# A change to a kernel

A Trainium2 kernel in raw Bass. Each change is traced through the code before it is run; then its result is given, and at the end why.

## The inputs

From the reference program:

~~~python
D_MODEL = 2048
BATCH = 1
SEQ = 256
DEPTH = 2
HEAD_DIM = 64
A_Q_HEADS = D_MODEL // (2 * HEAD_DIM)
A_KV_HEADS = 2
A_WINDOW = 128
B_HEADS = D_MODEL // (2 * HEAD_DIM)
C_HEADS = D_MODEL // HEAD_DIM
C_PAIRS = ((128, 1), (512, 4), (2048, 16))
BLOCK = 128
D_FF = ((8 * D_MODEL // 3 + 255) // 256) * 256
N_EVEN = (DEPTH + 1) // 2
N_ODD = DEPTH // 2
EVEN_IN = (A_Q_HEADS + 2 * A_KV_HEADS + 3 * B_HEADS) * HEAD_DIM
EVEN_OUT = (A_Q_HEADS + B_HEADS) * HEAD_DIM
ODD_IN = 3 * C_HEADS * HEAD_DIM
ODD_OUT = C_HEADS * HEAD_DIM
RMS_EPS = 1e-6
kernel_name = 'hybrid_swa_sink_stickbreak_dilated'
_drawn_inputs = setup_inputs
def setup_inputs(seed: int = 0) -> dict:
    key = jax.random.key(seed)
    ks = jax.random.split(key, 15)
    def normal(k, shape, scale):
        return jax.random.normal(k, shape, jnp.float32) * scale
    out_scale = (2.0 * DEPTH) ** -0.5
    return {
        'x': normal(ks[0], (BATCH, SEQ, D_MODEL), 1.0),
        'attn_norm': 1.0 + normal(ks[1], (DEPTH, D_MODEL), 0.1),
        'ffn_norm': 1.0 + normal(ks[2], (DEPTH, D_MODEL), 0.1),
        'even_w_in': normal(ks[3], (N_EVEN, D_MODEL, EVEN_IN), D_MODEL ** -0.5),
        'even_q_norm': 1.0 + normal(ks[4], (N_EVEN, HEAD_DIM), 0.1),
        'even_k_norm': 1.0 + normal(ks[5], (N_EVEN, HEAD_DIM), 0.1),
        'even_sinks': normal(ks[6], (N_EVEN, A_Q_HEADS), 0.5),
        'even_w_out': normal(ks[7], (N_EVEN, EVEN_OUT, D_MODEL), EVEN_OUT ** -0.5 * out_scale),
        'odd_w_in': normal(ks[8], (N_ODD, D_MODEL, ODD_IN), D_MODEL ** -0.5),
        'odd_q_norm': 1.0 + normal(ks[9], (N_ODD, HEAD_DIM), 0.1),
        'odd_k_norm': 1.0 + normal(ks[10], (N_ODD, HEAD_DIM), 0.1),
        'odd_w_out': normal(ks[11], (N_ODD, ODD_OUT, D_MODEL), ODD_OUT ** -0.5 * out_scale),
        'ffn_w_gate': normal(ks[12], (DEPTH, D_MODEL, D_FF), D_MODEL ** -0.5),
        'ffn_w_up': normal(ks[13], (DEPTH, D_MODEL, D_FF), D_MODEL ** -0.5),
        'ffn_w_down': normal(ks[14], (DEPTH, D_FF, D_MODEL), D_FF ** -0.5 * out_scale),
    }
def setup_inputs(seed=0):
    import zlib
    import numpy as np
    out = dict(_drawn_inputs(seed))
    spreads = {}
    factors = {'even_q_norm': 6.21,
     'even_k_norm': 5.646,
     'even_sinks': 23.683,
     'odd_q_norm': 4.162,
     'odd_k_norm': 4.096}
    for name, (base, spread) in spreads.items():
        noise = np.random.default_rng([zlib.crc32(name.encode()), seed]).standard_normal(out[name].shape)
        drawn = base * np.exp(spread * noise) if base else spread * noise
        out[name] = __import__('jax').numpy.asarray(drawn.astype(out[name].dtype))
    for name, factor in factors.items():
        out[name] = (out[name] * factor).astype(out[name].dtype)
    return out
~~~

## The kernel

This version passes the check below. Parts that the changes do not touch are left out, as marked.

~~~python
from contextlib import ExitStack, contextmanager
import numpy as np
import concourse.bass as bass
from concourse import mybir
F32 = mybir.dt.float32
F32R = mybir.dt.float32r
U16 = mybir.dt.uint16
ALU = mybir.AluOpType
ACT = mybir.ActivationFunctionType
AX_X = mybir.AxisListType.X
P = 128
HD = 64
GROUP = 8
NB = 512
CHUNK = 4 * NB
HALF = CHUNK // 2
RAW = 4
SPLIT = 4
AHEAD = 3
EPS = 1e-6
NEG = -1e30
PLAIN_Q, PLAIN_K = -1, -2
S384 = 3 * P
PAIRS = GROUP // 2
FOUR = (0, 1, 2, 3)
GROUPS_A = ((4, 7, 10, 13, 16, 19, 22, 25, 28, 31, 34, 37), (0, 1, 2, 3, None, 4, 5, 6, 7), 3)
FIRST_B = ((39, 42, 45, 48, 51, 54), FOUR, 2)
SLOTS24 = ((1, 5, 9, 13, 17, 21), FOUR, 2)
MERGE = 6
TURN_A = (8, 10, 11, 13, 16, 17, 19, 20)
TURN24 = (7, 9, 11, 13)
class Count:
    def __init__(self):
        self.c, self.per, self.i = 0, 0, None
    def past(self, n):
        return self.i is not None or self.c >= n
    def value(self, more=0, unit=1):
        at = (self.c + more) * unit
        return at if self.i is None else self.i * (self.per * unit) + at
    def slot(self, ring, more=0):
        assert self.per % ring == 0
        return (self.c + more) % ring
    def turn(self, ring, more=0, plus=0, unit=1):
        at = ((self.c + more) // ring + plus) * unit
        return at if self.i is None else self.i * (self.per // ring * unit) + at
class Counts:
    def __init__(self):
        self.half = Count()
        self.chunk = Count()
        self.x = Count()
        self.xT = Count()
        self.rms = Count()
        self.norm = Count()
        self.qkT = Count()
        self.pair = Count()
        self.hT = Count()
        self.kt = Count()
        self.sets = [Count(), Count()]
    @contextmanager
    def loop(self, eng, rounds, sets=(0, 0), **per):
        known = {"half": self.half, "chunk": self.chunk, "norm": self.norm, "qkT": self.qkT, "pair": self.pair,
                 "hT": self.hT, "kt": self.kt}
        every = [(v, per.get(k, 0)) for k, v in known.items()] + list(zip(self.sets, sets))
        start = [v.c for v, _ in every]
        with eng.Fori(0, rounds) as i:
            for v, k in every:
                v.i, v.per = (i, k) if k else (None, 0)
            yield i
            for (v, k), c in zip(every, start):
                assert v.c == c + k, (v.c, c, k)
                v.i, v.c, v.per = None, c + rounds * k, 0
def steps_at(slots, k, kind):
    at, pairs, lag = slots
    visit, later = [], []
    for i, t in enumerate(at):
        qk, mid, pv = (pairs[v] if 0 <= v < len(pairs) else None for v in (i, i - 1, i - lag))
        gone = sum(v is not None for v in pairs[:max(i - lag, 0)])
        if t == k:
            if kind == "stick":
                visit = [("mid", mid, gone), ("pv", pv, gone), ("qk", qk, gone), ("hi", pv, gone)]
            else:
                visit = [("pv", pv, gone), ("hi", pv, gone), ("qk", qk, gone)]
        if t + 1 == k:
            later += [("scale", qk, gone), ("lo", pv, gone)]
        if t + MERGE == k and kind == "soft":
            later += [("merge", qk, gone)]
    return [step for step in visit + later if step[1] is not None]
def make_constants(n_a, n_c):
    q = np.arange(P)[:, None]
    k = np.arange(P)[None, :]
    dist = np.concatenate([q - k, q + P - k, q - k], 1)
    in_a = (dist >= 0) & (dist < 128)
    count = (((dist >= 0) & (dist <= 128)).astype(int) + ((dist >= 0) & (dist % 4 == 0))
             + ((dist >= 0) & (dist % 16 == 0)))
    c_mask = np.where(count > 0, np.log(np.maximum(count, 1)), NEG)
    keep = np.concatenate([k > q, np.ones((P, P)), k > q], 1)
    parts = {
        "minus_dist": -np.maximum(dist, 0.0),
        "a_mask": np.where(in_a, 0.0, NEG),
        "b_keep": keep,
        "b_mask": np.where(keep > 0, 0.0, NEG),
        "ident": np.eye(P),
        "tri": np.where(q >= k, -1.0, 0.0),
        "ones": np.full((P, P), -1.0),
        "slopes": np.tile(np.concatenate([2.0 ** (-8.0 * np.arange(1, n_a + 1) / n_a),
                                          2.0 ** (-8.0 * np.arange(1, n_c + 1) / n_c)]), (P, 1)),
        "half": np.full((P, 16), -0.5),
    }
    return np.concatenate([v.astype(np.float32) for v in parts.values()], 1), \
        {n: v.shape[1] for n, v in parts.items()}, c_mask.astype(np.float32)
def decoder_kernel(nc, widths, x_in, attn_norm, ffn_norm, even_w_in, even_q_norm, even_k_norm, even_sinks,
                   even_w_out, odd_w_in, odd_q_norm, odd_k_norm, odd_w_out, w_gate, w_up, w_down,
                   consts, c_mask_in, out):
    _, SEQ, D = x_in.shape
    FF = w_gate.shape[2]
    MT = SEQ // P
    KT = D // P
    JB = D // NB
    FB = FF // NB
    FK = FF // P
    NA = even_sinks.shape[1]
    NC = D // HD
    CG = NC // GROUP
    assert MT == 2 and KT == 16 and JB == 4 and NA == 2 * GROUP and FF % NB == 0
    AQ, AK = NA * HD, 2 * HD
    OFF, at = {}, 0
# ... lines 127 to 129 left out
    BIG = ("minus_dist", "a_mask", "b_keep", "b_mask", "tri", "ones")
    CONSTS = len(widths) - 1 - len(BIG) + 8 + 1
    HALVES = 4 + 8 * 8 + 2 * 4 * 8 + 3 * CG * 8 + 2 * (2 * FB * 8 + FK * 2)
    BQ = AQ + 2 * AK
    with ExitStack() as ctx:
        def sb(name, shape, dt, stack=ctx):
            return stack.enter_context(nc.sbuf_tensor(name, shape, dt))
        def sem(name):
            return ctx.enter_context(nc.semaphore(name))
# ... lines 139 to 158 left out
        qT = sb("qT", [P, 4, SEQ], F32)
# ... lines 160 to 165 left out
        p_wordsT = sb("p_wordsT", [P, 2, 2, 2, S384], U16)
# ... lines 167 to 181 left out
        acc = [ctx.enter_context(nc.psum_tensor(f"acc{i}", [P, NB], F32)) for i in range(4)]
        work_all = ctx.enter_context(nc.psum_tensor("work", [P, 4, NB], F32))
        work = [work_all[:, i, :] for i in range(4)]
# ... lines 185 to 202 left out
        msq_ready = sem("msq_ready")
        rstd_ready = sem("rstd_ready")
        hsum_ready = sem("hsum_ready")
        hrstd_ready = sem("hrstd_ready")
        normed = sem("normed")
        qkT_done = sem("qkT_done")
        qkT_ready = sem("qkT_ready")
        s_done = sem("s_done")
        s_ready = sem("s_ready")
        p_made = sem("p_made")
        mid_done = sem("mid_done")
        pt_ready = sem("pt_ready")
        log_ready = sem("log_ready")
        mid_ready = sem("mid_ready")
        o_done = sem("o_done")
        ohi_ready = sem("ohi_ready")
        oT_ready = sem("oT_ready")
        words_ready = sem("words_ready")
        p_split = sem("p_split")
        p_turned = [sem(f"p_turned{i}") for i in range(2)]
        wordsT_loaded = sem("wordsT_loaded")
        hT_ready = sem("hT_ready")
        shi_ready = sem("shi_ready")
        slo_ready = sem("slo_ready")
        abs_ready = sem("abs_ready")
# ... lines 228 to 231 left out
        dist_added = sem("dist_added")
# ... lines 233 to 240 left out
        def xT_banks(j, pair):
            return (work[0:2], work[2:4], acc[0:2])[j % 2 if pair is None else pair]
        def heads_view(t):
            return t.rearrange("p m (h d) -> p (m h) d", d=HD)
        k_dup = k_nat[:, 0, :].rearrange("p (m n) -> p m n", m=MT)
        def score_banks(j, kind):
            b0 = 0 if kind == "soft" else 2 * (j % 2)
            return work_all[:, b0:b0 + 2, 0:S384]
        def out_banks(j, kind):
            b0 = 2 if kind == "soft" else 2 * (j % 2)
            return work_all[:, b0:b0 + 2, S384:NB]
        def both(t):
            return t.unsqueeze(1).broadcast_to([P, 2, S384])
        def taken_out(eng, n):
            for free, taken in zip(acc_free, n.sets):
                if taken.past(1):
                    eng.wait_ge(free, taken.value())
        def walk(eng, e):
            n = Counts()
            e.n = n
            norm_a = e.norm_a
            def half(**what):
                e.half(**what)
                n.half.c += 1
            def evacuate(dst, acc_set):
                e.evacuate(dst, acc_set)
                n.sets[acc_set].c += 1
            def xT(gain, j, needs=None, pair=None):
                e.xT(gain, j, needs, pair)
                n.xT.c += 1
            def norm_b(t):
                e.norm_b(t)
                n.norm.c += 1
            def qkT(src, dst, gain):
                e.qkT(src, dst, gain)
                n.qkT.c += 1
            def attend(slots, k, kind, kt0, layer_c=None, kv=None):
                for what, j, gone in steps_at(slots, k, kind):
                    e.attend(what, j, gone, kind, kt0, layer_c, kv)
                if k == slots[0][-1] + 1:
                    n.pair.c += sum(v is not None for v in slots[1])
            def block(acc_set, src=(xT_hi, xT_lo), extra=None, first=False, added=None):
                x0 = n.xT.c // JB * JB if n.xT.c % JB else n.xT.c - JB
                for k in range(8):
                    half(src=src, kts=(2 * k, 2 * k + 1), acc_set=acc_set, start=k == 0, stop=k == 7,
                         needs=(xT_ready, x0 + k // 2 + 1) if first else None, added=added)
                    if extra:
                        extra(k)
            def residual(banks):
                e.residual(banks)
                n.x.c += 1
            def down_residual(j, behind=0):
                e.down_residual(j, behind)
                n.x.c += 1
            def rms(step):
                if 0 <= step < JB:
                    e.squares(step)
                if step == JB:
                    e.rms()
                    n.rms.c += 1
# ... lines 301 to 326 left out
                def with_gate(k):
                    if k == 1:
                        xT(2 + layer, 3, x0)
                    rms(k - 2)
# ... lines 331 to 336 left out
                def hidden(j, k):
                    if k == 1:
                        e.hidden_words()
                    if k == 3:
                        e.hidden_turn()
                    if k == 7:
                        e.hidden(j)
                        n.hT.c += 1
                def ff_block(j, extra=None):
                    block(0, extra=lambda k: hidden(j, k))
                    e.gate(0)
                    n.sets[0].c += 1
                    block(1, extra=extra)
                    e.up(1)
                    n.sets[1].c += 1
                def stage(kt, slot):
                    e.stage(kt, slot)
                    n.kt.c += 1
# ... lines 355 to 357 left out
                def rows(at, tiles=4, start=False):
                    for t in range(tiles):
                        half(down=0, stage=t, start=start and t == 0)
                        if start:
                            hidden(FB - 1, 2 * t)
                        stage(at + t + 1, (t + 1) % 4)
                        half(down=1, stage=t, start=start and t == 0)
                        if start:
                            hidden(FB - 1, 2 * t + 1)
# ... lines 367 to 397 left out
            def with_a_queries(k):
                rms(k + 1)
                if k == 3:
                    e.evacuate_kv(1)
                    n.sets[1].c += 1
                if k == 4:
                    norm_a(k_dup)
                if k == 6:
                    norm_b(k_dup)
            block(0, extra=with_a_queries)
            evacuate(q_nat, 0)
            def layer0(t):
                if t == 0:
                    norm_a(q_nat)
                if t == 2:
                    norm_b(q_nat)
                if t == 3:
                    qkT(k_dup, kT, 1)
                    qkT(q_nat, qT, 0)
                attend(GROUPS_A, t, "soft", 0, 0, 0)
                if t == 9:
                    norm_a(q_nat)
                if t == 11:
                    norm_b(q_nat)
                if t == 16:
                    qkT(q_nat, qT, 0)
                if t == 17:
                    evacuate(q_nat, 0)
                if t == 38:
                    evacuate(v_nat, 0)
                    qkT(q_nat, qT, PLAIN_Q)
                    qkT(k_nat, kT, PLAIN_K)
                attend(FIRST_B, t, "stick", 8)
            block(1, extra=layer0)
            evacuate(q_nat, 1)
            block(0, extra=lambda k: layer0(8 + k))
            block(1, extra=lambda k: layer0(16 + k))
# ... lines 435 to 445 left out
            def with_queries(k):
                if k == 0:
                    down_residual(3, 1)
                if k == 1:
                    xT(1, 2, x0, pair=1)
                if k == 3:
                    xT(1, 3, x0 + 1, pair=0)
                rms(k - 2)
# ... lines 454 to 463 left out
                def at(t):
                    attend(SLOTS24, t, "soft", g * 4, slope0)
                    if t in (11, 19):
                        norm_a(q_nat if t == 11 else k_nat)
                    if t in (14, 22):
                        norm_b(q_nat if t == 14 else k_nat)
                    if t == 21:
                        qkT(q_nat, qT, 2)
# ... lines 472 to 482 left out
        def nothing(*args, **named):
            return None
        class Steps:
            def __init__(self, begin=nothing, first_split=nothing, half=nothing, evacuate=nothing,
                         evacuate_kv=nothing, xT=nothing, norm_a=nothing, norm_b=nothing, qkT=nothing,
                         attend=nothing, partial=nothing, residual=nothing, down_residual=nothing,
                         squares=nothing, rms=nothing, gate=nothing, up=nothing, hidden_words=nothing,
                         hidden_turn=nothing, hidden=nothing, stage=nothing):
                self.n, self.begin, self.first_split = None, begin, first_split
                self.half, self.evacuate, self.evacuate_kv, self.xT = half, evacuate, evacuate_kv, xT
                self.norm_a, self.norm_b, self.qkT, self.attend = norm_a, norm_b, qkT, attend
                self.partial, self.residual, self.down_residual = partial, residual, down_residual
                self.squares, self.rms = squares, rms
                self.gate, self.up, self.hidden, self.stage = gate, up, hidden, stage
                self.hidden_words, self.hidden_turn = hidden_words, hidden_turn
        block = ctx.enter_context(nc.Block())
        @block.sync
        def _(sp):
            n = Counts()
            def chunk(src, tiles=None):
                if n.chunk.past(RAW):
                    sp.wait_ge(lo_ready, n.chunk.value(1 - RAW, unit=2))
                s = n.chunk.slot(RAW)
                dst = raw[:, s, :]
                if tiles:
                    dst = dst.rearrange("p (t n) -> p t n", t=tiles)
                sp.dma_start(dst, src).then_inc(raw_loaded[s], 16)
                n.chunk.c += 1
            def columns(w, cols, which=range(KT // 4), turn=()):
                wv = w.rearrange("(c t p) n -> c p t n", t=4, p=P)
                for k in which:
                    chunk(wv[k][:, :, cols], 4)
                    if k in turn:
                        turn_weights()
            turned = Count()
            def turn_weights():
                turned.c += 1
                b = (turned.c - 1) % 2
                sp.wait_ge(p_split, turned.c)
                if turned.c > 2:
                    sp.wait_ge(pt_ready, turned.c - 2 + (NA // 2 if turned.c - 2 > NA // 2 else 0))
                sp.dma_start_transpose(p_wordsT[:, b, :, :, :].rearrange("p w h (k q) -> p (w h k) q", q=P),
                                       p_words[:, b, :, :, :].rearrange("p w h k -> p (w h k)")
                                       ).then_inc(p_turned[b], 16)
            def within(turns, first):
                return [t - first for t in turns if first <= t < first + 4]
            def out_projection(w, turns=()):
                for which in (range(3), [3]):
                    for j in range(JB):
                        first = 3 * j if len(which) == 3 else 12 + j
                        columns(w, slice(j * NB, (j + 1) * NB), which,
                                [k for i, k in enumerate(which) if first + i in turns])
            def feed_forward(layer):
                with n.loop(sp, FB, chunk=8) as j:
                    columns(w_gate[layer], bass.ds(j * NB, NB))
                    columns(w_up[layer], bass.ds(j * NB, NB))
                with n.loop(sp, FK // 4 - 1, chunk=4) as j:
                    for t in range(4):
                        chunk(w_down[layer][bass.ds(j * (4 * P) + t * P, P), :])
                for t in (FK - 4, FK - 3):
                    chunk(w_down[layer][t * P:(t + 1) * P, :])
                rest = w_down[layer][(FK - 2) * P:, :].rearrange("(t p) n -> p t n", p=P)
                for b in range(2):
                    chunk(rest[:, :, b * HALF:(b + 1) * HALF], 2)
            kv = even_w_in[0].rearrange("(c t p) n -> c p t n", t=8, p=P)
            for j in range(JB):
# ... lines 549 to 551 left out
                if j == 0:
                    sp.dma_start(ident[:, :], consts[:, OFF["ident"]:OFF["ident"] + P]).then_inc(gain_loaded, 16)
                if j in (0, JB - 1):
                    chunk(kv[j // 2][:, :, AQ:AQ + 2 * AK], 8)
            columns(even_w_in[0], slice(0, NB), range(2))
            for name in BIG:
                sp.dma_start(c[name][:, :], consts[:, OFF[name]:OFF[name] + widths[name]]).then_inc(big_loaded, 16)
            columns(even_w_in[0], slice(0, NB), range(2, KT // 4))
            for i, first in enumerate([NB] + [BQ + t * AQ + g * NB for g in range(2) for t in range(3)]):
                columns(even_w_in[0], slice(first, first + NB), turn=within(TURN_A, 4 * i))
            out_projection(even_w_out[0])
            feed_forward(0)
            sp.wait_ge(s_ready, 2 * PAIRS)
            sp.dma_start(c["a_mask"][:, :], c_mask_in).then_inc(mask_loaded, 16)
            for g in range(CG):
                turns = [t for t in TURN24 if t < 12 and g >= 1] + [t - 12 for t in TURN24 if t >= 12 and g >= 2]
# ... lines 568 to 571 left out
            for j in range(JB):
                for m in range(MT):
                    sp.wait_ge(result_ready, j * MT + m + 1)
                    sp.dma_start(out[0, m * P:(m + 1) * P, j * NB:(j + 1) * NB],
                                 x[:, m, j * NB:(j + 1) * NB]).then_inc(stored, 16)
            sp.wait_ge(stored, 16 * JB * MT)
        @block.gpsimd
        def _(pool):
            def begin():
                for name in widths:
                    if name not in BIG and name != "ident":
                        pool.dma_start(c[name][:, :],
                                       consts[:, OFF[name]:OFF[name] + widths[name]]).then_inc(const_loaded, 16)
                for col, g in enumerate((even_q_norm, even_k_norm, odd_q_norm, odd_k_norm)):
                    for r in range(2):
                        pool.dma_start(qk_gain[r * HD:(r + 1) * HD, col:col + 1],
                                       g.rearrange("a d -> d a")).then_inc(const_loaded, 16)
                pool.dma_start(sinks[:, :], even_sinks[0:1, :].broadcast_to([P, NA])).then_inc(const_loaded, 16)
                pool.wait_ge(const_loaded, 16 * CONSTS)
            def rms():
                pool.wait_ge(msq_ready, e.n.rms.value(1))
                pool.tensor_tensor(rstd[:, :], msq[:, :], c["half"][:, 0:MT], ALU.pow).then_inc(rstd_ready, 1)
            def norm_b(t):
                pool.wait_ge(hsum_ready, e.n.norm.value(1))
                w = GROUP if t is k_dup else MT * GROUP
                pool.tensor_tensor(hrstd[:, 0:w], hsum[:, 0:w], c["half"][:, 0:w], ALU.pow).then_inc(hrstd_ready, 1)
            e = Steps(begin=begin, rms=rms, norm_b=norm_b)
            walk(pool, e)
        @block.scalar
        def _(act):
            def split(more):
                n = e.n
                if n.half.i is None and n.half.c + more >= HALVES:
                    return
                s, r = n.half.slot(SPLIT, more), n.half.slot(2 * RAW, more)
                act.wait_ge(raw_loaded[r // 2], n.half.turn(2 * RAW, more, plus=1, unit=16))
                if n.half.i is not None or n.half.c + more >= SPLIT:
                    act.wait_ge(half_used, n.half.value(more + 1 - SPLIT))
                act.activation(w_hi[:, s, :], raw[:, r // 2, (r % 2) * HALF:(r % 2 + 1) * HALF],
                               ACT.Copy).then_inc(hi_ready, 1)
            def begin():
                for r, g in ((0, attn_norm), (2 * KT, ffn_norm)):
                    act.dma_start(s_buf[r:r + 2 * KT, 0, 0:P],
                                  g.rearrange("l (t p) -> (l t) p", p=P)).then_inc(gain_loaded, 16)
                act.preload_act_table_set("natural_log_exp_and_others")
                act.wait_ge(gainT_done, 1)
                act.activation(gains[:, :], work[3][:, 0:4 * KT], ACT.Copy).then_inc(gains_ready, 1)
                act.wait_ge(gains_ready, 1)
            def evacuate(dst, acc_set):
                n = e.n
                act.wait_ge(half_used, n.half.value())
                act.wait_ge(rstd_ready, n.rms.value())
                if dst is v_nat:
                    act.wait_ge(o_done, n.pair.value())
                elif n.qkT.past(1):
                    act.wait_ge(qkT_done, n.qkT.value())
                for m in range(MT):
                    last = act.activation(dst[:, m, :], acc[2 * acc_set + m][:, :], ACT.Copy, scale=rstd[:, m:m + 1])
                last.then_inc(acc_free[acc_set], 1)
            def evacuate_kv(acc_set):
                act.wait_ge(half_used, e.n.half.value())
                act.wait_ge(rstd_ready, 1)
                for m in range(MT):
                    for g in range(2):
                        for r in range(2):
                            act.activation(k_dup[:, m, (2 * g + r) * HD:(2 * g + r + 1) * HD],
                                           acc[2 * acc_set + m][:, g * HD:(g + 1) * HD], ACT.Copy,
                                           scale=rstd[:, m:m + 1])
                    last = act.activation(v_nat[:, m, 0:AK], acc[2 * acc_set + m][:, AK:2 * AK], ACT.Copy,
                                          scale=rstd[:, m:m + 1])
                last.then_inc(acc_free[acc_set], 1)
            def xT_high(gain, j, needs, pair):
                act.wait_ge(xT_done, e.n.xT.value(1))
                for t in range(4):
                    kt = 4 * j + t
                    last = act.activation(xT_hi[:, kt, :],
                                          xT_banks(j, pair)[t // 2][:, (t % 2) * SEQ:(t % 2 + 1) * SEQ],
                                          ACT.Copy, scale=gains[:, gain * KT + kt:gain * KT + kt + 1])
                last.then_inc(xhi_ready, 1)
            def squares(j):
# ... lines 652 to 662 left out
                last.then_inc(sumsq_ready, 1)
            def qkT(src, dst, gain):
                act.wait_ge(qkT_done, e.n.qkT.value(1))
                if e.n.qkT.c == 0 and e.n.qkT.i is None:
                    act.wait_ge(qgain_made, 1)
                banks = work[2:4] if dst is kT else work[0:2]
                if src is k_dup:
                    banks = banks[0:1]
                scale = {PLAIN_Q: HD ** -0.5, PLAIN_K: 1.0}[gain] if gain < 0 else qk_gain[:, gain:gain + 1]
                for b, bank in enumerate(banks):
                    last = act.activation(dst[:, 2 * b:2 * b + 2, :].rearrange("p a b -> p (a b)"), bank[:, :],
                                          ACT.Copy, scale=scale)
                last.then_inc(qkT_ready, 1)
            def attend(what, j, gone, kind, kt0, slope, kv):
                n = e.n
                pair = n.pair.value(j + 1)
                before = n.pair.value(j) if n.pair.past(1) or j else None
                if what == "hi":
                    act.wait_ge(o_done, pair)
                    dst = oT_hi[:, bass.ds(kt0 + j, 1), :].rearrange("p a (m q) -> p (a m) q", m=MT)
                    act.activation(dst, out_banks(j, kind), ACT.Copy).then_inc(ohi_ready, 1)
                soft = pair if kv is not None else pair - NA // 2
                if what == "merge":
                    b = (soft - 1) % 2
                    act.wait_ge(p_turned[b], 16 * ((soft + 1) // 2))
                    if before is not None:
                        act.wait_ge(o_done, before)
                    whole = t_buf[:, :, :].rearrange("p h k -> p (h k)").bitcast(U16).rearrange("p (n w) -> p n w", w=2)
                    for w in range(2):
                        last = act.activation(whole[:, :, w], p_wordsT[:, b, w, :, :].rearrange("p h k -> p (h k)"),
                                              ACT.Copy)
                    last.then_inc(pt_ready, 1)
                if (what, kind) == ("mid", "stick"):
                    act.wait_ge(s_ready, pair)
                    act.activation(p_buf[:, :, :], p_buf[:, :, :], ACT.Exp).then_inc(pt_ready, 1)
                if (what, kind) == ("qk", "soft"):
                    act.wait_ge(s_ready, pair)
                    if soft > 1:
                        act.wait_ge(p_split, soft - 1)
                    for b in range(2):
                        for m, (lo, hi) in enumerate(((0, P), (P, S384))):
                            last = act.activation(p_buf[:, b, lo:hi], s_buf[:, b, lo:hi], ACT.Exp,
                                                  bias=nmax[:, b, m:m + 1], accum_out=den[:, b, m:m + 1])
                        if kv is not None:
                            at = slope + 2 * j + b
                            last = act.activation(sink_e[:, b, :], nmax[:, b, :], ACT.Exp, bias=sinks[:, at:at + 1])
                    last.then_inc(p_made, 1)
                if (what, kind) == ("qk", "stick"):
                    act.wait_ge(s_done, pair)
                    act.wait_ge(mid_ready, before)
                    k = pair - NA // 2
                    act.activation(s_buf[:, :, :], score_banks(j, kind), ACT.Abs).then_inc(abs_ready, 1)
# ... lines 715 to 718 left out
            def gate(acc_set):
                n = e.n
                act.wait_ge(half_used, n.half.value())
                act.wait_ge(rstd_ready, n.rms.value())
                if n.sets[1].past(1):
                    act.wait_ge(acc_free[1], n.sets[1].value())
                for m in range(MT):
                    last = act.activation(silu_g[:, m, :], acc[2 * acc_set + m][:, :], ACT.Silu,
                                          scale=rstd[:, m:m + 1])
                last.then_inc(acc_free[acc_set], 1)
            def hidden_turn():
                n = e.n
                act.wait_ge(words_ready, n.hT.value(1))
                act.nop(nofuse=True)
                for w in range(2):
                    for m in range(MT):
                        act.dma_start_transpose(wordsT[:, w, :, m * P:(m + 1) * P],
                                                words[:, w, m, :]).then_inc(wordsT_loaded, 16)
            def stage(kt, t):
                n = e.n
                act.wait_ge(hT_ready, n.hT.value())
                if n.kt.past(4):
                    act.wait_ge(half_used, n.half.value(-4))
                act.activation(stage_hi[:, t, :], hT[:, bass.ds(kt, 1), :].rearrange("p a b -> p (a b)"),
                               ACT.Copy).then_inc(shi_ready, 1)
            e = Steps(begin=begin, first_split=split, half=lambda **w: split(AHEAD), evacuate=evacuate,
                      evacuate_kv=evacuate_kv, xT=xT_high, squares=squares, qkT=qkT, attend=attend,
# ... lines 746 to 748 left out
        def _(dve):
            def split(more):
                n = e.n
                if n.half.i is None and n.half.c + more >= HALVES:
                    return
                s, r = n.half.slot(SPLIT, more), n.half.slot(2 * RAW, more)
                dve.wait_ge(hi_ready, n.half.value(more + 1))
                dve.tensor_tensor(w_lo[:, s, :], raw[:, r // 2, (r % 2) * HALF:(r % 2 + 1) * HALF],
                                  w_hi[:, s, :].bitcast(F32), ALU.subtract).then_inc(lo_ready, 1)
            def first_split(k):
                if k < AHEAD - 1:
                    split(k)
            def evacuate_kv(acc_set):
                dve.wait_ge(const_loaded, 16 * CONSTS)
                for col in (0, 2):
                    last = dve.tensor_scalar(qk_gain[:, col:col + 1], qk_gain[:, col:col + 1], HD ** -0.5, None,
                                             ALU.mult)
                last.then_inc(qgain_made, 1)
            def xT_low(gain, j, needs, pair):
                dve.wait_ge(xhi_ready, e.n.xT.value(1))
                for t in range(4):
                    kt = 4 * j + t
                    last = dve.scalar_tensor_tensor(
                        out=xT_lo[:, kt, :], in0=xT_banks(j, pair)[t // 2][:, (t % 2) * SEQ:(t % 2 + 1) * SEQ],
                        scalar=gains[:, gain * KT + kt:gain * KT + kt + 1], in1=xT_hi[:, kt, :].bitcast(F32),
                        op0=ALU.mult, op1=ALU.subtract)
                last.then_inc(xT_ready, 1)
            def rms():
                k = e.n.rms.value(1)
                dve.wait_ge(sumsq_ready, k * JB)
                dve.tensor_reduce(msq[:, :], sumsq[:, :, :], AX_X, ALU.add).then_inc(sum_made, 1)
                dve.wait_ge(sum_made, k)
                dve.tensor_scalar(msq[:, :], msq[:, :], 1.0 / D, EPS, ALU.mult, ALU.add).then_inc(msq_ready, 1)
            def norm_a(t):
                k = e.n.norm.value(1)
                v = heads_view(t)
                w = v.shape[1]
                sqv = sq[:, :, :].rearrange("p m n -> p (m n)")[:, 0:w * HD].rearrange("p (h d) -> p h d", d=HD)
                taken_out(dve, e.n)
                dve.tensor_tensor(sqv, v, v, ALU.mult).then_inc(sq_made, 1)
                dve.wait_ge(sq_made, k)
                dve.tensor_reduce(hsum[:, 0:w], sqv, AX_X, ALU.add).then_inc(hsum_made, 1)
                dve.wait_ge(hsum_made, k)
                dve.tensor_scalar(hsum[:, 0:w], hsum[:, 0:w], 1.0 / HD, EPS, ALU.mult, ALU.add).then_inc(hsum_ready, 1)
            def norm_b(t):
                v = heads_view(t)
                w = v.shape[1]
                dve.wait_ge(hrstd_ready, e.n.norm.value(1))
                dve.tensor_tensor(v, v, hrstd[:, 0:w].unsqueeze(2).broadcast_to([P, w, HD]),
                                  ALU.mult).then_inc(normed, 1)
            def attend(what, j, gone, kind, kt0, slope, kv):
                n = e.n
                pair = n.pair.value(j + 1)
# ... lines 802 to 809 left out
                if (what, kind) == ("mid", "stick"):
                    dve.wait_ge(mid_done, pair - NA // 2)
                    dve.wait_ge(o_done, n.pair.value(j))
                    dve.tensor_tensor(p_buf[:, :, :], score_banks(j, kind), both(c["b_mask"][:, :]),
                                      ALU.add).then_inc(s_ready, 1)
                if (what, kind) == ("qk", "soft"):
# ... lines 816 to 818 left out
                    for b in range(2):
                        at = bass.ds(slope + 2 * j + b, 1)
                        last = dve.scalar_tensor_tensor(out=s_buf[:, b, :], in0=c["minus_dist"][:, :],
                                                        scalar=c["slopes"][:, at], in1=work[b][:, 0:S384],
                                                        op0=ALU.mult, op1=ALU.add)
                    last.then_inc(dist_added, 1)
                    if kv is None:
                        dve.wait_ge(mask_loaded, 16)
                    dve.wait_ge(dist_added, soft)
                    dve.nop(nofuse=True)
                    for b in range(2):
# ... lines 830 to 833 left out
                    last.then_inc(max_made, 1)
                    dve.wait_ge(max_made, soft)
                    if kv is None:
                        last = dve.tensor_scalar(nmax[:, :, :], smax[:, :, :], -1.0, None, ALU.mult)
# ... lines 838 to 843 left out
                if (what, kind) == ("scale", "soft"):
                    dve.wait_ge(p_made, soft)
                    if kv is not None:
                        dve.tensor_tensor(den[:, :, :], den[:, :, :], sink_e[:, :, :], ALU.add).then_inc(den_made, 1)
                        dve.wait_ge(den_made, pair)
                    dve.reciprocal(rden[:, :, :], den[:, :, :]).then_inc(rden_made, 1)
                    dve.wait_ge(rden_made, soft)
                    for b in range(2):
                        for m, (lo, hi) in enumerate(((0, P), (P, S384))):
# ... lines 853 to 857 left out
                    if soft > 2:
                        dve.wait_ge(p_turned[at], 16 * ((soft - 1) // 2))
                    parts = p_buf[:, :, :].rearrange("p h k -> p (h k)").bitcast(U16).rearrange("p (n w) -> p n w", w=2)
                    for w in range(2):
# ... lines 862 to 873 left out
            def partial(banks, j):
                n = e.n
                dve.wait_ge(half_used, n.half.value())
                dve.wait_ge(sumsq_ready, n.rms.value(unit=JB))
                for m in range(MT):
                    xs = x[:, m, j * NB:(j + 1) * NB]
                    last = dve.tensor_tensor(xs, banks[m][:, :], xs, ALU.add)
                last.then_inc(acc_free[j % 2], 1)
            def residual(banks):
                n = e.n
                j = n.x.c % JB
                dve.wait_ge(half_used, n.half.value())
                for s in range(2):
                    dve.wait_ge(acc_free[s], n.sets[s].value())
                for m in range(MT):
                    xs = x[:, m, j * NB:(j + 1) * NB]
                    last = dve.tensor_tensor(xs, banks[m][:, :], xs, ALU.add)
                last.then_inc(x_ready, 1)
# ... lines 892 to 908 left out
            def up(acc_set):
                n = e.n
                dve.wait_ge(half_used, n.half.value())
                dve.wait_ge(acc_free[0], n.sets[0].value())
                if n.hT.past(1):
                    dve.wait_ge(words_ready, n.hT.value())
                for m in range(MT):
                    last = dve.scalar_tensor_tensor(out=hid[:, m, :], in0=acc[2 * acc_set + m][:, :],
                                                    scalar=rstd[:, m:m + 1], in1=silu_g[:, m, :],
                                                    op0=ALU.mult, op1=ALU.mult)
                last.then_inc(acc_free[acc_set], 1)
            def hidden_words():
                n = e.n
                dve.wait_ge(acc_free[1], n.sets[1].value())
                if n.hT.past(1):
                    dve.wait_ge(wordsT_loaded, n.hT.value(unit=4 * 16))
                pairs = hid[:, :, :].rearrange("p m n -> p (m n)").bitcast(U16).rearrange("p (n w) -> p n w", w=2)
                for w in range(2):
                    last = dve.tensor_copy(words[:, w, :, :].rearrange("p m n -> p (m n)"), pairs[:, :, w])
                last.then_inc(words_ready, 1)
            def hidden(j):
                n = e.n
                dve.wait_ge(wordsT_loaded, n.hT.value(1, unit=4 * 16))
                pairs = hT[:, bass.ds(j * 4, 4), :].rearrange("p a q -> p (a q)").bitcast(U16)
                for w in range(2):
                    last = dve.tensor_copy(pairs.rearrange("p (n w) -> p n w", w=2)[:, :, w],
                                           wordsT[:, w, :, :].rearrange("p a q -> p (a q)"))
                last.then_inc(hT_ready, 1)
            def stage(kt, t):
                dve.wait_ge(shi_ready, e.n.kt.value(1))
                dve.tensor_tensor(stage_lo[:, t, :], hT[:, bass.ds(kt, 1), :].rearrange("p a b -> p (a b)"),
                                  stage_hi[:, t, :].bitcast(F32), ALU.subtract).then_inc(slo_ready, 1)
            e = Steps(first_split=first_split, half=lambda **w: split(AHEAD - 1), evacuate_kv=evacuate_kv, xT=xT_low,
                      rms=rms, norm_a=norm_a, norm_b=norm_b, attend=attend, partial=partial,
                      residual=residual, down_residual=down_residual, up=up, hidden_words=hidden_words,
                      hidden=hidden, stage=stage)
            walk(dve, e)
        @block.tensor
        def _(pe):
            def begin():
                pe.wait_ge(gain_loaded, 16 * 3)
                pe.transpose(work[3][:, 0:4 * KT], s_buf[0:4 * KT, 0, 0:P],
                             ident[0:4 * KT, 0:4 * KT]).then_inc(gainT_done, 1)
            def three(out_ps, x_hi, x_lo, wh, wl, start, stop):
                pe.matmul(out_ps, x_hi, wh, start=start, stop=False)
                pe.matmul(out_ps, x_hi, wl, start=False, stop=False)
                return pe.matmul(out_ps, x_lo, wh, start=False, stop=stop)
            def half(src=None, kts=None, acc_set=None, start=False, stop=False, width=NB, needs=None,
                     added=None, down=None, stage=None, staged_since=0):
                n = e.n
                s = n.half.slot(SPLIT)
                pe.wait_ge(lo_ready, n.half.value(1))
                if down is None:
                    if start and n.sets[acc_set].past(1):
                        pe.wait_ge(acc_free[acc_set], n.sets[acc_set].value())
                    if start and added is not None:
# ... lines 965 to 987 left out
            def four_by_two(src, banks, tiles=4):
                for t in range(tiles):
                    for m in range(MT):
                        at = (t % 2) * SEQ + m * P
                        last = pe.transpose(banks[t // 2][:, at:at + P], src(m, t), ident[:, :])
                return last
            def xT(gain, j, needs, pair):
                n = e.n
                if needs is None:
                    pe.wait_ge(x_loaded[j], 32)
                else:
                    pe.wait_ge(x_ready, needs)
                if n.xT.c >= 2:
                    pe.wait_ge(xT_ready, n.xT.c - 1)
                if n.xT.c == 1:
                    pe.wait_ge(gains_ready, 1)
                four_by_two(lambda m, t: x[:, m, (4 * j + t) * P:(4 * j + t + 1) * P],
                            xT_banks(j, pair)).then_inc(xT_done, 1)
            def qkT(src, dst, gain):
                n = e.n
                if gain < 0:
                    taken_out(pe, n)
                else:
                    pe.wait_ge(normed, n.norm.value())
                if dst is kT and n.pair.past(1):
                    pe.wait_ge(oT_ready, n.pair.value())
                banks = work[2:4] if dst is kT else work[0:2]
                four_by_two(lambda m, t: src[:, m, t * P:(t + 1) * P], banks,
                            2 if src is k_dup else 4).then_inc(qkT_done, 1)
            def attend(what, j, gone, kind, kt0, slope, kv):
                n = e.n
                pair = n.pair.value(j + 1)
                rows = [slice(b * HD, (b + 1) * HD) for b in range(2)]
                if what == "pv":
                    pe.wait_ge(pt_ready, pair)
                    if n.pair.past(1) or j:
                        pe.wait_ge(oT_ready, n.pair.value(j))
                    pt, o = t_buf if kind == "soft" else p_buf, out_banks(j, kind)
                    for k, m, first, stop in ((0, 1, True, False), (0, 0, True, True), (1, 1, False, True)):
                        for b in range(2):
                            h = 2 * (j % 4) + b if kv is None else j // 4
                            last = pe.matmul(o[rows[b], m, :], v_nat[:, k, h * HD:(h + 1) * HD],
                                             pt[:, b, (k + m) * P:(k + m + 1) * P], start=first, stop=stop)
                    last.then_inc(o_done, 1)
                if (what, kind) == ("mid", "stick"):
                    pe.wait_ge(mid_ready, pair)
                    pe.wait_ge(oT_ready, n.pair.value(gone))
                    banks = score_banks(j, kind)
                    for b in range(2):
                        pe.matmul(banks[:, b, :], c["tri"][:, :], t_buf[:, b, :], start=False, stop=False,
                                  skip_group_check=True)
                        last = pe.matmul(banks[:, b, P:SEQ], c["ones"][:, :], t_buf[:, b, SEQ:S384], start=False,
                                         stop=True, skip_group_check=True)
                    last.then_inc(mid_done, 1)
                if what == "qk" and j % PAIRS == 0:
                    pe.wait_ge(qkT_ready, n.qkT.value())
                    taken_out(pe, n)
                if (what, kind) == ("qk", "soft"):
                    soft = pair if kv is not None else pair - NA // 2
                    if soft > 1:
                        pe.wait_ge(dist_added, soft - 1)
                    key = j if kv is None else j // 4
                    for m, (lo, hi) in ((1, (P, S384)), (0, (0, P))):
                        for b in range(2):
                            last = pe.matmul(work[b][:, lo:hi], qT[rows[b], j % 4, m * P:(m + 1) * P],
                                             kT[rows[b], key, 0:hi - lo], start=True, stop=True)
                    last.then_inc(s_done, 1)
                if (what, kind) == ("qk", "stick"):
                    banks = score_banks(j, kind)
                    for b in range(2):
                        pe.matmul(banks[:, b, 0:SEQ], kT[rows[b], j, 0:P], qT[rows[b], j, :], start=True, stop=False,
                                  skip_group_check=True)
                    for b in range(2):
                        last = pe.matmul(banks[:, b, SEQ:S384], kT[rows[b], j, P:SEQ], qT[rows[b], j, P:SEQ],
                                         start=False, stop=False, skip_group_check=True)
                    last.then_inc(s_done, 1)
            e = Steps(begin=begin, half=half, xT=xT, qkT=qkT, attend=attend)
            walk(pe, e)
_INS = ['x', 'attn_norm', 'ffn_norm', 'even_w_in', 'even_q_norm', 'even_k_norm', 'even_sinks', 'even_w_out',
        'odd_w_in', 'odd_q_norm', 'odd_k_norm', 'odd_w_out', 'ffn_w_gate', 'ffn_w_up', 'ffn_w_down']
def kernel(**inputs):
# ... lines 1069 to 1075 left out
    for name, a in [(name, inputs[name]) for name in _INS] + [('consts', consts), ('c_mask', c_mask)]:
        a = _np.ascontiguousarray(a)
        arrays[f"in_{name}_dram"] = a
        args.append(nc.dram_tensor(f"in_{name}_dram", a.shape, _mybir.dt.from_np(a.dtype), kind="ExternalInput").ap())
    args.append(nc.dram_tensor("out_0_dram", inputs['x'].shape, _mybir.dt.float32, kind="ExternalOutput").ap())
# ... lines 1081 to 1084 left out
~~~

## The check

Each version is built for the chip and then run in the instruction-level simulator with its race detector on. The run must end, and the outputs must be finite and agree with the reference within bounds. A version can fail by a data race, a semaphore race, a deadlock, NaN or inf, wrong values, a read of memory that it has not written, or a refusal by the build. The simulator fills memory that was never written with NaN and refuses most reads of bytes that still belong to an earlier tile.

## Change 1, to the kernel above

~~~diff
--- before.py
+++ after.py
@@ -23,12 +23,11 @@
 S384 = 3 * P
 PAIRS = GROUP // 2
 FOUR = (0, 1, 2, 3)
-GROUPS_A = ((4, 7, 10, 13, 16, 19, 22, 25, 28, 31, 34, 37), (0, 1, 2, 3, None, 4, 5, 6, 7), 3)
-FIRST_B = ((39, 42, 45, 48, 51, 54), FOUR, 2)
-SLOTS24 = ((1, 5, 9, 13, 17, 21), FOUR, 2)
-MERGE = 6
-TURN_A = (8, 10, 11, 13, 16, 17, 19, 20)
-TURN24 = (7, 9, 11, 13)
+GROUPS_A = ((4, 7, 11, 14, 17, 21, 24, 27, 31, 34, 37), (0, 1, 2, 3, 4, 5, 6, 7), 3, 7)
+FIRST_B = ((39, 42, 45, 48, 51, 54), FOUR, 2, 0)
+SLOTS24 = ((1, 5, 9, 13, 17, 21), FOUR, 2, 6)
+TURN_A = (7, 9, 11, 12, 14, 16, 17, 19)
+TURN24 = (5, 7, 9, 11)
 class Count:
     def __init__(self):
         self.c, self.per, self.i = 0, 0, None
@@ -70,7 +69,7 @@
                 assert v.c == c + k, (v.c, c, k)
                 v.i, v.c, v.per = None, c + rounds * k, 0
 def steps_at(slots, k, kind):
-    at, pairs, lag = slots
+    at, pairs, lag, merge = slots
     visit, later = [], []
     for i, t in enumerate(at):
         qk, mid, pv = (pairs[v] if 0 <= v < len(pairs) else None for v in (i, i - 1, i - lag))
@@ -82,8 +81,9 @@
                 visit = [("pv", pv, gone), ("hi", pv, gone), ("qk", qk, gone)]
         if t + 1 == k:
             later += [("scale", qk, gone), ("lo", pv, gone)]
-        if t + MERGE == k and kind == "soft":
-            later += [("merge", qk, gone)]
+        for w in range(2):
+            if t + merge + w == k and kind == "soft":
+                later += [(("merge low", "merge high")[w], qk, gone)]
     return [step for step in visit + later if step[1] is not None]
 def make_constants(n_a, n_c):
     q = np.arange(P)[:, None]
@@ -212,6 +212,7 @@
         p_made = sem("p_made")
         mid_done = sem("mid_done")
         pt_ready = sem("pt_ready")
+        pt_merged = sem("pt_merged")
         log_ready = sem("log_ready")
         mid_ready = sem("mid_ready")
         o_done = sem("o_done")
@@ -419,7 +420,7 @@
                     norm_a(q_nat)
                 if t == 11:
                     norm_b(q_nat)
-                if t == 16:
+                if t == 15:
                     qkT(q_nat, qT, 0)
                 if t == 17:
                     evacuate(q_nat, 0)
@@ -520,7 +521,7 @@
                 b = (turned.c - 1) % 2
                 sp.wait_ge(p_split, turned.c)
                 if turned.c > 2:
-                    sp.wait_ge(pt_ready, turned.c - 2 + (NA // 2 if turned.c - 2 > NA // 2 else 0))
+                    sp.wait_ge(pt_merged, 2 * (turned.c - 2))
                 sp.dma_start_transpose(p_wordsT[:, b, :, :, :].rearrange("p w h (k q) -> p (w h k) q", q=P),
                                        p_words[:, b, :, :, :].rearrange("p w h k -> p (w h k)")
                                        ).then_inc(p_turned[b], 16)
@@ -682,16 +683,15 @@
                     dst = oT_hi[:, bass.ds(kt0 + j, 1), :].rearrange("p a (m q) -> p (a m) q", m=MT)
                     act.activation(dst, out_banks(j, kind), ACT.Copy).then_inc(ohi_ready, 1)
                 soft = pair if kv is not None else pair - NA // 2
-                if what == "merge":
-                    b = (soft - 1) % 2
-                    act.wait_ge(p_turned[b], 16 * ((soft + 1) // 2))
-                    if before is not None:
-                        act.wait_ge(o_done, before)
+                if what in ("merge low", "merge high"):
+                    b, w = (soft - 1) % 2, int(what == "merge high")
+                    if w == 0:
+                        act.wait_ge(p_turned[b], 16 * ((soft + 1) // 2))
+                        if before is not None:
+                            act.wait_ge(o_done, before)
                     whole = t_buf[:, :, :].rearrange("p h k -> p (h k)").bitcast(U16).rearrange("p (n w) -> p n w", w=2)
-                    for w in range(2):
-                        last = act.activation(whole[:, :, w], p_wordsT[:, b, w, :, :].rearrange("p h k -> p (h k)"),
-                                              ACT.Copy)
-                    last.then_inc(pt_ready, 1)
+                    act.activation(whole[:, :, w], p_wordsT[:, b, w, :, :].rearrange("p h k -> p (h k)"),
+                                   ACT.Copy).then_inc(pt_merged, 1)
                 if (what, kind) == ("mid", "stick"):
                     act.wait_ge(s_ready, pair)
                     act.activation(p_buf[:, :, :], p_buf[:, :, :], ACT.Exp).then_inc(pt_ready, 1)
@@ -1019,7 +1019,10 @@
                 pair = n.pair.value(j + 1)
                 rows = [slice(b * HD, (b + 1) * HD) for b in range(2)]
                 if what == "pv":
-                    pe.wait_ge(pt_ready, pair)
+                    if kind == "soft":
+                        pe.wait_ge(pt_merged, 2 * (pair if kv is not None else pair - NA // 2))
+                    else:
+                        pe.wait_ge(pt_ready, pair - NA // 2)
                     if n.pair.past(1) or j:
                         pe.wait_ge(oT_ready, n.pair.value(j))
                     pt, o = t_buf if kind == "soft" else p_buf, out_banks(j, kind)
~~~

### Trace

1. The hunks, in order.
 - Tables: `GROUPS_A` loses its `None` entry; slots become 4, 7, 11, 14, 17, 21, 24, 27, 31, 34, 37, lag 3, merge 7. `FIRST_B` gains merge 0 and `SLOTS24` merge 6; `TURN_A` and `TURN24` move earlier.
 - `steps_at`: unpacks four fields; a soft pair gets "merge low" at slot+merge and "merge high" one step later.
 - New semaphore `pt_merged`.
 - `layer0`: `qkT(q_nat, qT, 0)` moves from t = 16 to t = 15 (work[0:2], qT).
 - SP `turn_weights`: waits `pt_merged` instead of `pt_ready` (p_wordsT reuse).
 - ScalarE merge: one activation per step into t_buf, each incrementing `pt_merged`.
 - PE "pv": waits `pt_merged` for soft, `pt_ready` less 8 for stick.

2. Tuple shape. `slots[0][-1]` and `slots[1]` still mean the times and the pairs. With 11 times, pair 7 is at index 7 (t = 27) and its "pv" at index 10 (t = 37). The pair count moves at t = 38, before `qkT(q_nat, qT, PLAIN_Q)` in the same call, as the times 37+1 give. All eight pairs receive qk, scale, merges, pv, hi and lo. Any further table in the left-out walk lines cannot be examined.

3. Semaphore values. A soft pair adds 2 to `pt_merged`; PE waits `2 * soft`. Pair 0 waits 2, pair 7 waits 16, and the first layer-1 pair (`pair - NA // 2`, as for the other soft counts) uses the same `soft` numbering on ACT and PE. Stick pairs 9 to 12 wait `pt_ready` 1 to 4, and `pt_ready` is now incremented only by the stick Exp. The counts agree, and a single engine makes each increment.

4. t_buf order. Pair 0: merges at 11 and 12, pv at 14. Pair 1: merges at 14 and 15, pv at 17. Pair 2: 18 and 19, pv at 21. Pair 7: 34 and 35, pv at 37. Can merge low of pair 1 overwrite t_buf before pv of pair 0 has read it? `act.wait_ge(o_done, before)` with before = 1 holds it until PE's last matmul of pair 0, and merge high follows it on ACT's queue, which is strict FIFO. For `SLOTS24`: 1 gives 7 and 8, pv at 9; 13 gives 19 and 20, pv at 21. The stick pairs, which also use t_buf, start at 39, after 35. This closes on `o_done`.

5. p_wordsT reuse and deadlock. A chunk serves two halves, so chunk c+1 first feeds half 2c+2, which ACT splits at step 2c-1; a turn after chunk c can only wait on work up to step 2c-2.
 - Turn 1, chunk 7, limit 12: pair 0 is scaled at 5.
 - Turn 3, chunk 11, limit 20: scale of pair 2 at 12, merge high of pair 0 at 12.
 - Turn 5, chunk 14, limit 26: scale at 18, merge high of pair 2 at 19.
 - Turn 8, chunk 19, limit 36: scale of pair 7 at 28, merge high of pair 5 at 29.
 In the other direction, chunk c is issued after halves up to 2c-7 are split: chunk 19 needs half 31, split well before pair 7's merge at 34; chunk 9 needs half 11, before merge 14. No cycle appears. For `TURN24` the last turn, chunk 11, needs halves up to 15 and serves a merge at 19; its waits, scale at 14 and merge high of pair 1 at 12, precede step 20. The group lines on SP are partly left out, so the phase there is not settled further.

6. The moved qkT: does the new q data exist? `norm_a(q_nat)` is at 9 and `norm_b(q_nat)` at 11; PE waits `normed` at `n.norm.value()`, which is 3. ScalarE's later `evacuate(q_nat, 0)` at 17 waits `qkT_done`. qT itself: PE's qk of pair 3 at 14 precedes the transposes on PE, and ACT writes qT after `qkT_done`. Pair 4 at 17 has j % 4 == 0 and waits `qkT_ready`. The data side holds.

7. The moved qkT: what of its destination? `banks = work[2:4] if dst is kT else work[0:2]`, so the transposes write columns 0:512 of work[0] and work[1]. Those same banks hold pair 3's scores, written at t = 14 by `pe.matmul(work[b][:, lo:hi], ...)`. VectorE reads them at t = 14 in `in1=work[b][:, 0:S384]` and then increments `dist_added` to 4. Which wait makes PE's step 15 follow that read?
 - PE's `qkT` waits only `normed` here: gain is 0, so no `taken_out`; dst is qT, so no `oT_ready`. `normed` 3 comes from VectorE's step 11.
 - PE has waited `dist_added` only up to `soft - 1` = 3, before pair 3's own matmuls.
 - At t = 15 attend gives PE nothing: scale and lo are VectorE's, merge high is ACT's. At t = 14 pv of pair 0 waits `pt_merged` 2, from ACT's step 12.

8. The remaining printed path is `pe.wait_ge(lo_ready, n.half.value(1))` in `half`. VectorE's half is `split(AHEAD - 1)`, so at step h it splits half h+2 before its extra of step h. PE's half 15 thus needs the increment VectorE made at step 13, ahead of both its attend(13) and attend(14). So `lo_ready` does not cover the read at 14.

 The old spacing checks this reasoning: qk of pair 3 at 13, qkT at 16. Half 16 needs the split VectorE makes at step 14, after attend(13), and VectorE is strict FIFO. The former gap of three steps was ordered by `lo_ready`; the new gap of one is not. Half's left-out lines cannot be inspected, but their printed arguments show no pair-dependent wait.

9. Consequence. After `s_done` reaches 4, PE runs half 15's matmuls and then the transposes into work[0] and work[1], while VectorE may still be waiting for, or reading, pair 3's scores. It is write against read on the same bytes and the same PSUM bank and quadrants; the Trainium skill's PSUM page says that the hardware does not arbitrate such an overlap, raises a collision, and mostly gives the reader wrong data. Overwritten scores would also give wrong attention weights, but the unordered access comes first.

10. Other places, briefly. The final layer-0 transposes at 38 come eleven steps after the last soft qk at 27, covered by `lo_ready`. The first q transpose, at 3, precedes any scores. Layer 1's `qkT(q_nat, qT, 2)` at 21 follows the last qk at 13. The merge operands are the former ones, ScalarE in SBUF, with one activation per step.

11. Weighing. The merge split and the turn schedule close. The t = 15 transposes into work[0:2] are left unordered with VectorE's read of pair 3's scores on every schedule, so a race report is expected first, with wrong values behind it. The reservation is the left-out part of `half`.

Verdict before the run: it fails with a data race (chance of passing: 8 in 100).

### Result

The version failed with a data race.

~~~text
PsumBankConflict: PSUM bank conflict (core 0): DVE READ(work) and the earlier PE WRITE(work) both use PSUM bank 4, partitions 0-31, and nothing orders them: the earlier instruction is PE instruction #455 and engine DVE is only synchronized with PE instructions through #439.
Prior Instruction I-5510 :  PE Matmult out=[dt.float32@work_set+384:[[2048, 128], [1, 128]]] in=[dt.float32@ident_set:[[128, 128], [1, 128]], dt.float32@q_nat_set+640:[[1024, 128], [1, 128]]] start_tensor_calc=True stop_tensor_calc=True is_transpose=True tile_size=(128, 128) tile_position=(0, 0) 
Current Instruction I-3065 : DVE TensorScalarPtr wait:S[s_done]>=4 out=[dt.float32@s_buf_set:[[768, 128], [1, 384]]] in=[dt.float32@minus_dist_set:[[384, 128], [1, 384]], dt.float32@slopes_set+6:[[48, 128], [1, 1]], dt.float32@work_set:[[2048, 128], [1, 384]]] op0=AluOpType.mult reverse0=False op1=AluOpType.add reverse1=False apply_transpose=False is_tensor_scalar_addr=False is_scalar_tensor_tensor=True is_tensor_tensor_scan=False negate_second_output=False 
~~~

## Trying a fix

Trace step 7 found this: PE instruction #455 is a transpose of the qkT moved to t = 15, writing work columns from 384, while VectorE's pair 3 read waits only s_done 4. Its dist_added increment to 4 is not awaited, and VectorE knows PE only through #439.

~~~diff
--- before.py
+++ after.py
@@ -1010,4 +1010,6 @@
                 else:
                     pe.wait_ge(normed, n.norm.value())
+                    if gain == 0 and n.qkT.c > 1:
+                        pe.wait_ge(dist_added, PAIRS)
                 if dst is kT and n.pair.past(1):
                     pe.wait_ge(oT_ready, n.pair.value())
~~~

Both score banks of pair 3 are read before dist_added reaches 4, so waiting for PAIRS orders the transposes after them. VectorE's step 14 needs s_done 4, which PE issued earlier, and half 16's split, whose inputs precede PE's step 15, so no cycle appears. Moving qkT back to t = 16 would still leave lo_ready short. The main risk is a left-out reader of pt_ready or a layer-1 turn phase that the first stop hid. Chance of passing: 84 in 100.

The patched version passed the check.

The pass confirms that the wait closes the reported conflict; the patched version was not run on a chip. It cures the fault and keeps the merge split, the turn tables and t = 15. Given up is only the overlap of these transposes, and PE work queued behind them, with pair 3's read. The constant `PAIRS` is the number of soft pairs scored before these transposes, and must be recounted if that number changes. No other printed place needs mending.

## Why change 1 failed

The rule comes from the message and the Trainium skill's PSUM page: two engines that use one bank and quadrant must be ordered. Before the change, the three-step gap did that through `lo_ready`, since half 16's split followed pair 3's read on VectorE's strict FIFO. A chip can be harmed: a collision gives wrong reads, and an early transpose overwrites the scores (not run).

The trace in hindsight. The forecast before the first run was right. Steps 7 and 8 decided it and hold. Step 10's "final layer-0 transposes at 38" is unsupported: the `NA // 2` subtracted from `pair` for layer 1 leaves room for eight stick pairs and `FIRST_B` holds four, so later transposes likely stand in left-out lines. Step 8 leaned on unseen lines of `half`; the message's missing order settles that doubt. Step 5's open `TURN24` phase is settled in the simulator by the pass of the patched version, which keeps the turn tables.

To carry over. When a schedule table or a step is moved, recount for every shared PSUM bank which semaphore orders the old reader before the new writer, since an order given incidentally by a look-ahead counter such as `lo_ready` can vanish when the gap shrinks.
